# A change to a kernel

A Trainium2 kernel in Tile for eight cores. Each change is traced through the code before it is run; then its result is given, and at the end why.

## The inputs

From the reference program:

~~~python
D_MODEL = 1024
BATCH = 1
SEQ = 1024
DEPTH = 1
CHUNK = 64
Q_BLOCK = 128
A_HEADS = 8
A_HEAD_DIM = 64
A_WIDTH = A_HEADS * A_HEAD_DIM
IDX_HEADS = 8
IDX_DIM = 64
TOPK_MAX = 256
REL_BUCKETS = 32
REL_MAX_DIST = 128
B_WIDTH = 512
CONV_K = 31
PLE_DIM = 256
EPS = 1e-6
IN_SIZES = (A_WIDTH, A_WIDTH, A_WIDTH, A_WIDTH,
            IDX_HEADS * IDX_DIM, IDX_DIM, IDX_HEADS,
            2 * B_WIDTH, B_WIDTH,
            D_MODEL, D_MODEL)
IN_WIDTH = 4 * A_WIDTH + IDX_HEADS * IDX_DIM + IDX_DIM + IDX_HEADS + 3 * B_WIDTH + 2 * D_MODEL
kernel_name = "hybrid_dsa_conformer_gated_block"
_first_inputs = setup_float32
_narrow_inputs = setup_float32
~~~

## The kernel

This version passes the check below.

~~~python
import numpy as np
import ml_dtypes
import concourse.bass as bass
from concourse import mybir
ALL = ("core_a", "core_b", "hbm")
BF = mybir.dt.bfloat16
FH = mybir.dt.float16
F32 = mybir.dt.float32
ACTF = mybir.ActivationFunctionType
ALU = mybir.AluOpType
AX = mybir.AxisListType
GROUPS = [list(range(8))]
BIG = 1.0e30
NT = 16
TOPK = 256.0
def input_shard_spec():
    return {"x": (None, ALL, None), "p": (None, None, ALL, None)}
def _bucket_onehot():
    import math
    rel = np.arange(384) - 255
    half, max_exact = 16, 8
    base = np.where(rel > 0, half, 0)
    n = np.abs(rel)
    nf = np.maximum(n, 1).astype(np.float32)
    large = max_exact + (
        np.log(nf / np.float32(max_exact)).astype(np.float32)
        / np.float32(math.log(128 / max_exact))
        * np.float32(half - max_exact)
    ).astype(np.int32)
    large = np.minimum(large, half - 1)
    b = base + np.where(n < max_exact, n, large)
    oh = np.zeros((32, 384), np.float32)
    oh[b, np.arange(384)] = 1.0
    oh[15] -= 1.0
    return oh.astype(ml_dtypes.bfloat16)
def kernel(tc, ins, outs):
    nc = tc.nc
    x, p, w_in = ins["x"], ins["p"], ins["w_in"]
    out = outs[0]
    V, S, G, T, Q = nc.vector, nc.scalar, nc.gpsimd, nc.tensor, nc.sync
    bf = lambda a: np.ascontiguousarray(a.astype(ml_dtypes.bfloat16))
    c_onehot = nc.inline_tensor(_bucket_onehot(), name="c_onehot")
    c_mask = nc.inline_tensor(
        bf(np.where(np.arange(1792) < 896, -BIG, 0.0)[None, :]), name="c_mask")
    pw2 = (1.0 + 2.0**-12) * (2.0 ** -np.arange(1, NT + 2))
    c_pow2 = nc.inline_tensor(np.tile(pw2.astype(np.float32), (128, 1)), name="c_pow2")
    koh = np.zeros((4, 8, 1024), np.float16)
    for h in range(8):
        koh[h % 4, h, :] = 1.0
    c_koh = nc.inline_tensor(koh, name="c_koh")
    with (
        tc.sbuf_pool(name="c", bufs=1) as C,
        tc.psum_pool(name="ps", bufs=4) as PS,
        tc.psum_pool(name="pb", bufs=2) as PB,
        tc.psum_pool(name="pa", bufs=1) as PA,
        tc.tile_pool(name="dr", bufs=1, space=bass.MemoryType.DRAM) as DR,
    ):
        def ps(shape, dt=F32):
            return PS.tile(shape, dt, name="psf", tag="psf")
        def pb_(shape, dt=F32):
            return PB.tile(shape, dt, name="psb", tag="psb")
        xo = C.tile([128, 1024], BF, name="xo")
        Q.dma_start(out=xo[:], in_=x[0, :, :])
        pid = nc.sync.partition_id()
        pidv = nc.vector.partition_id()
        pida = nc.scalar.partition_id()
        g8 = C.tile([8, 128], BF, name="g8")
        Q.dma_start(out=g8[:], in_=ins["norm_in_g"][0, :].rearrange("(k p) -> k p", p=128))
        w_kw = C.tile([128, 8, 72], BF, name="w_kw")
        kp = lambda ap: ap.rearrange("(k p) c -> p k c", p=128)
        Q.dma_start(out=w_kw[:], in_=kp(w_in[0, :, 2560:2632]))
        kT = C.tile([68, 8, 1024], FH, name="kT")
        onehot = C.tile([32, 384], BF, name="onehot")
        Q.dma_start(out=onehot[:], in_=c_onehot[:, :])
        rb = C.tile([32, 8], BF, name="rb")
        Q.dma_start(out=rb[:], in_=ins["rel_bias"][:, :])
        Q.dma_start(out=kT[64:68, :, :], in_=c_koh[:, :, :])
        cw = C.tile([33, 128], BF, name="cw")
        G.memset(cw[:], 0.0)
        for b in range(2):
            Q.dma_start(out=cw[1 - b : 32 - b, b * 64 : b * 64 + 64], in_=ins["conv_w"][0, :, 0, bass.ds(pid * 64, 64)])
            Q.dma_start(out=cw[32:33, b * 64 : b * 64 + 64], in_=ins["conv_b"][0:1, bass.ds(pid * 64, 64)])
        w_qi = C.tile([128, 8, 512], BF, name="w_qi", tag="w_qi")
        Q.dma_start(out=w_qi[:], in_=kp(w_in[0, :, 2048:2560]))
        def shard(dst, c0, n):
            Q.dma_start(out=dst, in_=kp(w_in[0, :, bass.ds(pid * n + c0, n)]))
        w_kv = C.tile([128, 8, 128], BF, name="w_kv")
        shard(w_kv[:, :, 0:64], 512, 64)
        shard(w_kv[:, :, 64:128], 1024, 64)
        maskb = C.tile([128, 1024], BF, name="maskb")
        Q.dma_start(out=maskb[:, 0:896], in_=c_mask[0:1, bass.ds(pid * 128, 896)].to_broadcast([128, 896]))
        pow2 = C.tile([128, NT + 1], F32, name="pow2")
        Q.dma_start(out=pow2[:], in_=c_pow2[:, :])
        dum = C.tile([128, 512], FH, name="dum")
        G.memset(dum[:], 0.0)
        mhalf = C.tile([128, 1], F32, name="mhalf")
        V.memset(mhalf[:], -0.5)
        ones = C.tile([128, 128], BF, name="ones")
        V.memset(ones[:], 1.0)
        ident = C.tile([128, 128], BF, name="ident")
        G.affine_select(ident[:], ones[:], pattern=[[-1, 128]], compare_op=ALU.is_equal, fill=0.0,
                        base=0, channel_multiplier=1)
        identh = C.tile([128, 128], FH, name="identh")
        V.tensor_copy(identh[:], ident[:])
        flip = C.tile([128, 128], BF, name="flip")
        G.affine_select(flip[:], ones[:], pattern=[[1, 128]], compare_op=ALU.is_equal, fill=0.0,
                        base=-127, channel_multiplier=1)
        ident4 = C.tile([128, 4, 128], BF, name="ident4")
        V.tensor_copy(ident4[:], ident[:].unsqueeze(1).to_broadcast([128, 4, 128]))
        V.memset(maskb[:, 896:1024], 0.0)
        V.memset(maskb[0:64, 960:1024], -BIG)
        acc = PA.tile([128, 1024], F32, name="acc", tag="acc")
        for _ in range(8):
            T.matmul(acc[:, 0:512], dum[:, 0:128], dum[:], start=True, stop=True)
        kix2 = C.tile([64, 16, 128], FH, name="kix2")
        hTall = C.tile([128, 8, 8, 128], FH, name="hTall")
        vv = C.tile([128, 8, 8, 66], FH, name="vv")
        crecv = C.tile([128, 8, 64], FH, name="crecv")
        grecv = C.tile([128, 8, 384], FH, name="grecv")
        cc_cm = tc.collective(
            replica_groups=GROUPS,
            shared_outs=[kix2[:], hTall[:], kT[0:64], vv[:], crecv[:], grecv[:]], sems=6)
        cc = cc_cm.__enter__()
        junk = C.tile([128, 1024], BF, name="junk")
        junka = C.tile([128, 1024], BF, name="junka")
        ss2 = C.tile([128, 2], F32, name="ss2")
        S.activation(junka[:, 0:512], xo[:, 0:512], ACTF.Square, accum_out=ss2[:, 0:1])
        V.tensor_tensor_reduce(junk[:, 512:1024], xo[:, 512:1024], xo[:, 512:1024], 1.0, 0.0,
                               ALU.mult, ALU.add, ss2[:, 1:2])
        ms = C.tile([128, 1], F32, name="ms")
        V.tensor_tensor(ms[:], ss2[:, 0:1], ss2[:, 1:2], ALU.add)
        V.tensor_scalar(ms[:], ms[:], 1.0 / 1024, 1e-6, ALU.mult, ALU.add)
        r_o = C.tile([128, 1], F32, name="r_o")
        G.tensor_tensor(r_o[:], ms[:], mhalf[:], ALU.pow)
        gT = C.tile([128, 8], F32, name="gT")
        pg = ps([128, 8], BF)
        T.transpose(pg[:], g8[:], ident[0:8, 0:8])
        S.copy(gT[:], pg[:])
        hn = C.tile([128, 1024], FH, name="hn")
        hT = C.tile([128, 8, 128], FH, name="hT")
        for half in range(2):
            sl = slice(half * 512, half * 512 + 512)
            V.tensor_scalar(hn[:, sl], xo[:, sl], r_o[:], None, ALU.mult)
            pt = ps([128, 4, 128], FH)
            for k in range(4):
                kk = half * 4 + k
                T.transpose(pt[:, k, :], hn[:, kk * 128 : kk * 128 + 128], identh[:])
            if half == 0:
                V.tensor_tensor(hT[:, 0:4, :], pt[:], gT[:, 0:4].unsqueeze(2).to_broadcast([128, 4, 128]), ALU.mult)
            else:
                for k in range(4):
                    S.mul(hT[:, 4 + k, :], pt[:, k, :], gT[:, 4 + k : 5 + k])
        for _ in range(2):
            T.matmul(acc[:, 0:512], hT[:, 0, :], dum[:], start=True, stop=True)
        pk = ps([64, 128])
        for k in range(8):
            T.matmul(pk[:], w_kw[:, k, 0:64], hT[:, k, :], start=(k == 0), stop=(k == 7))
        kix_my = C.tile([64, 128], FH, name="kix_my")
        V.tensor_copy(kix_my[:], pk[:])
        for d in range(2):
            with tc.high_priority():
                cc.remote_dma_broadcast_einops(kix2[:, d * 8 : d * 8 + 8, :], kix_my[:], remote_sem=cc.sems[0],
                                               repeat="R p f -> S p R f")
        cc.wait_inc(cc.sems[0], 32, acquire=[kix2[:]])
        with tc.high_priority():
            cc.remote_dma_broadcast_einops(hTall[:], hT[:], remote_sem=cc.sems[1], repeat="R p k f -> S p R k f")
        cc.wait_inc(cc.sems[1], 16, acquire=[hTall[:]])
        pw = ps([128, 8])
        for k in range(8):
            T.matmul(pw[:], hT[:, k, :], w_kw[:, k, 64:72], start=(k == 0), stop=(k == 7))
        wabs = C.tile([128, 8], F32, name="wabs")
        S.activation(wabs[:], pw[:], ACTF.Abs)
        wsg = C.tile([128, 8], F32, name="wsg")
        V.tensor_scalar(wsg[:], pw[:], 0.0, 2.0, ALU.is_ge, ALU.mult)
        V.tensor_scalar(wsg[:], wsg[:], -1.0, None, ALU.add)
        wmx = C.tile([128, 1], F32, name="wmx")
        V.tensor_reduce(wmx[:], wabs[:], AX.X, ALU.max)
        V.tensor_scalar(wmx[:], wmx[:], 1e-30, 64.0, ALU.max, ALU.mult)
        V.reciprocal(wmx[:], wmx[:])
        V.tensor_scalar(wabs[:], wabs[:], wmx[:], None, ALU.mult)
        dsg = C.tile([128, 8, 128], FH, name="dsg")
        for h in range(8):
            V.tensor_scalar(dsg[:, h, :], identh[:], wsg[:, h : h + 1], None, ALU.mult)
        qix = C.tile([128, 4, 128], FH, name="qix")
        for _ in range(2):
            T.matmul(acc[:, 0:512], hT[:, 7, :], dum[:], start=True, stop=True)
        pq = ps([128, 4, 128])
        for m in range(4):
            for k in range(8):
                T.matmul(pq[:, m, :], w_qi[:, k, m * 128 : m * 128 + 128], hT[:, k, :],
                         start=(k == 0), stop=(k == 7))
        S.copy(qix[:, 0:2], pq[:, 0:2])
        V.tensor_copy(qix[:, 2:4], pq[:, 2:4])
        for _ in range(6):
            T.matmul(acc[:, 0:512], qix[:, 0, :], dum[:], start=True, stop=True)
        kixr = C.tile([128, 8, 128], FH, name="kixr")
        for n in range(2):
            V.tensor_copy(kixr[0:64, n * 4 : n * 4 + 4], kix2[:, bass.ds(pidv + 1 + 4 * n, 4), :])
            S.copy(kixr[64:128, n * 4 : n * 4 + 4], kix2[:, bass.ds(pida + 1 + 4 * n, 4), :])
        def gate(dst, after):
            G.tensor_copy(dst, after)
        def wload(src, kt, c0, n, name, after, tag=None):
            t = C.tile([128, kt, n], BF, name=name, tag=tag or name)
            if after is not None:
                gate(t[0:1, 0, 0:1], after)
            Q.dma_start(out=t[:], in_=kp(src[0, :, c0 : c0 + n]))
            return t
        g1 = kix2[0:1, 15, 0:1]
        w_gl = C.tile([128, 8, 128], BF, name="w_gl")
        gate(w_gl[0:1, 0, 0:1], g1)
        shard(w_gl[:, :, 0:64], 2632, 64)
        shard(w_gl[:, :, 64:128], 2632 + 512, 64)
        w_q = wload(w_in, 8, 0, 512, "w_q", g1)
        w_gz = C.tile([128, 8, 384], BF, name="w_gz")
        gate(w_gz[0:1, 0, 0:1], g1)
        shard(w_gz[:, :, 0:128], 4168, 128)
        shard(w_gz[:, :, 128:256], 5192, 128)
        shard(w_gz[:, :, 256:320], 1536, 64)
        shard(w_gz[:, :, 320:384], 3656, 64)
        cwT = C.tile([128, 34], F32, name="cwT")
        pcw = ps([128, 34], BF)
        T.transpose(pcw[:, 0:33], cw[:], ident[0:33, 0:33])
        S.copy(cwT[:, 0:33], pcw[:, 0:33])
        cwh = C.tile([128, 32], BF, name="cwh")
        gate(cwh[0:1, 0:1], g1)
        G.tensor_scalar(cwh[:], cwT[:, 0:32], 0.5, None, ALU.mult)
        dg = C.tile([128, 32, 64], BF, name="dg")
        for b in range(2):
            G.affine_select(dg[b * 64 : b * 64 + 64], cwh[b * 64 : b * 64 + 64].unsqueeze(2).to_broadcast([64, 32, 64]),
                            pattern=[[0, 32], [-1, 64]], compare_op=ALU.is_equal, fill=0.0, base=0,
                            channel_multiplier=1)
        rl = C.tile([128, 8, 1024], FH, name="rl", tag="big16")
        s = C.tile([128, 1024], F32, name="s")
        hi = C.tile([128, 2], F32, name="hi")
        nlo = C.tile([128, 2], F32, name="nlo")
        pend = []
        def score_sum(n, h):
            sl = slice(n * 512, n * 512 + 512)
            T.matmul(acc[:, sl], dsg[:, h, :], rl[:, h, sl], start=(h == 0), stop=(h == 7))
        for n in range(2):
            sl = slice(n * 512, n * 512 + 512)
            for hp in range(4):
                pds = [(pb_ if (n * 4 + hp) % 3 == 2 else ps)([128, 512]) for _ in range(2)]
                for b in range(2):
                    T.matmul(pds[b][:], qix[b * 64 : b * 64 + 64, hp, :], kixr[b * 64 : b * 64 + 64, n * 4 : n * 4 + 4, :],
                             start=True, stop=True)
                S.activation(rl[:, 2 * hp, sl], pds[0][:], ACTF.Relu, scale=wabs[:, 2 * hp : 2 * hp + 1])
                V.tensor_scalar(rl[:, 2 * hp + 1, sl], pds[1][:], 0.0, wabs[:, 2 * hp + 1 : 2 * hp + 2], ALU.max, ALU.mult)
                pend.append((n, 2 * hp))
                pend.append((n, 2 * hp + 1))
                while len(pend) > 4:
                    score_sum(*pend.pop(0))
            if n == 0:
                continue
            while pend:
                score_sum(*pend.pop(0))
        for n in range(2):
            sl = slice(n * 512, n * 512 + 512)
            V.tensor_tensor_reduce(s[:, sl], acc[:, sl], maskb[:, sl], 1.0, -3e38, ALU.add, ALU.max, hi[:, n : n + 1])
            V.tensor_tensor_reduce(junk[:, sl], maskb[:, sl], acc[:, sl], 1.0, -3e38, ALU.subtract, ALU.max,
                                   nlo[:, n : n + 1])
        with tc.high_priority():
            hi1 = C.tile([128, 1], F32, name="hi1")
            nlo1 = C.tile([128, 1], F32, name="nlo1")
            V.tensor_tensor(hi1[:], hi[:, 0:1], hi[:, 1:2], ALU.max)
            V.tensor_tensor(nlo1[:], nlo[:, 0:1], nlo[:, 1:2], ALU.max)
            rng = C.tile([128, 1], F32, name="rng")
            V.tensor_tensor(rng[:], hi1[:], nlo1[:], ALU.add)
            wid = C.tile([128, NT + 1], F32, name="wid")
            V.tensor_scalar(wid[:], pow2[:], rng[:], None, ALU.mult)
            slk = C.tile([128, 1], F32, name="slk")
            V.scalar_tensor_tensor(slk[:], rng[:], 2.0**-13, nlo1[:], ALU.mult, ALU.add)
            nslk = C.tile([128, 1], F32, name="nslk")
            V.tensor_scalar(nslk[:], slk[:], -1.0, None, ALU.mult)
            one = lambda name: C.tile([128, 1], F32, name=name, bufs=3)
            e = wid[:, 0:1]
            ub = nslk
            for i in range(NT):
                last = i == NT - 1
                c1, e2, ub2 = one("c1"), one("e"), one("ub")
                V.scalar_tensor_tensor(junk[:], s[:], e, ub[:].to_broadcast([128, 1024]), ALU.subtract, ALU.is_ge,
                                       accum_out=c1[:])
                V.scalar_tensor_tensor(ub2[:], e, ub[:], wid[:, i : i + 1] if last else wid[:, i + 1 : i + 2],
                                       ALU.add, ALU.subtract)
                V.tensor_scalar(e2[:], c1[:], TOPK - 0.5, wid[:, i : i + 1], ALU.is_ge, ALU.mult)
                e, ub = e2[:], ub2
            t1 = one("t1")
            V.tensor_tensor(t1[:], e, ub[:], ALU.add)
            M = C.tile([128, 1024], BF, name="M")
            V.tensor_scalar(M[:], s[:], t1[:], -BIG, ALU.is_lt, ALU.mult)
        kmy = C.tile([64, 16, 128], FH, name="kmy")
        vT = C.tile([64, 8, 128], FH, name="vT")
        vmy = C.tile([128, 16, 66], FH, name="vmy")
        G.memset(vmy[:, :, 64:66], 2.0)
        for n in range(2):
            pp = ps([128, 4, 128])
            for k in range(8):
                T.matmul(pp[:], w_kv[:, k, :], hTall[:, n * 4 : n * 4 + 4, k, :], start=(k == 0), stop=(k == 7))
            S.copy(kmy[:, n * 4 : n * 4 + 4, :], pp[0:64])
            G.tensor_copy(kmy[:, 8 + n * 4 : 12 + n * 4, :], kmy[:, n * 4 : n * 4 + 4, :])
            S.copy(vT[:, n * 4 : n * 4 + 4, :], pp[64:128])
        pv = ps([128, 8, 64], FH)
        for r in range(8):
            T.transpose(pv[:, r, :], vT[:, r, :], identh[0:64, 0:64])
        S.copy(vmy[:, 0:8, 0:64], pv[:])
        G.tensor_copy(vmy[:, 8:16, 0:64], vmy[:, 0:8, 0:64])
        def windows(t, n, step):
            ap = t[:, 1:9, 0:step]
            return bass.AP(ap.tensor, ap.offset, [list(ap.ap[0]), [step, 8], [1, n]])
        with tc.high_priority():
            cc.remote_dma_broadcast_einops(kT[0:64], windows(kmy, 1024, 128), remote_sem=cc.sems[2],
                                           rearrange="R p S f -> S p R f")
        cc.wait_inc(cc.sems[2], 16, acquire=[kT[0:64]])
        with tc.high_priority():
            cc.remote_dma_broadcast_einops(vv[:].rearrange("p h a f -> p h (a f)"), windows(vmy, 528, 66),
                                           remote_sem=cc.sems[3], rearrange="R p S f -> S p R f")
        cc.wait_inc(cc.sems[3], 16, acquire=[vv[:]])
        tab = C.tile([8, 384], BF, name="tab")
        pbt = ps([8, 384])
        T.matmul(pbt[:], rb[:], onehot[:], start=True, stop=True)
        S.copy(tab[:], pbt[:])
        tabd = DR.tile([8, 384], BF, name="tabd")
        Q.dma_start(out=tabd[:], in_=tab[:])
        Hk = C.tile([128, 8, 256], BF, name="Hk")
        win = tabd[:, 0:256]
        Q.dma_start(out=Hk[:], in_=bass.AP(win.tensor, win.offset, [[1, 128], [384, 8], [1, 256]]))
        qT = [C.tile([68, 4, 128], BF, name=f"qT{g}") for g in range(2)]
        pq2 = ps([128, 4, 128])
        for m in range(4):
            for k in range(8):
                T.matmul(pq2[:, m, :], w_q[:, k, m * 128 : m * 128 + 128], hT[:, k, :],
                         start=(k == 0), stop=(k == 7))
        for g in range(2):
            for b in range(2):
                S.mul(qT[g][0:64, b:4:2, :], pq2[b * 64 : b * 64 + 64, 2 * g : 2 * g + 2, :], 0.125)
        u2 = C.tile([128, 528], BF, name="u2")
        G.memset(u2[:, 0:15], 0.0)
        for n in range(2):
            pu = pb_([128, 512])
            for k in range(8):
                T.matmul(pu[:], w_gl[:, k, :], hTall[:, n * 4 : n * 4 + 4, k, :], start=(k == 0), stop=(k == 7))
            th = C.tile([64, 256, 2], FH, name="th", bufs=2)
            S.activation(th[:], pu[64:128].rearrange("p (a b) -> p a b", b=2), ACTF.Tanh, scale=0.5)
            lin = C.tile([64, 256, 2], FH, name="lin", bufs=2)
            S.copy(lin[:], pu[0:64].rearrange("p (a b) -> p a b", b=2))
            G.tensor_tensor(th[:], th[:], lin[:], ALU.mult)
            for b in range(2):
                G.tensor_tensor(u2[b * 64 : b * 64 + 64, 15 + n * 256 : 271 + n * 256], th[:, :, b], lin[:, :, b], ALU.add)
        kblk = lambda rows, h, jj: kT[0:rows, h, jj * 128 : jj * 128 + 128]
        Lb = C.tile([128, 8, 1024], BF, name="Lb", tag="big16")
        def logits(h):
            for n in range(2):
                pl = ps([128, 512])
                T.matmul(pl[:], qT[h // 4][0:64, h % 4, :], kT[0:64, h, n * 512 : n * 512 + 512],
                         start=True, stop=(n == 0))
                if n == 1:
                    T.matmul(pl[:, 256:512], flip[:], Hk[:, h, :], start=False, stop=True)
                S.copy(Lb[:, h, n * 512 : n * 512 + 512], pl[:])
        for h in range(4):
            logits(h)
        g2 = vmy[0:1, 15, 0:1]
        w_bb = wload(ins["w_branch_b"], 4, 0, 1024, "w_bb", g2)
        po = C.tile([128, 256], BF, name="po")
        Q.dma_start(out=po[:], in_=p[0, 0, :, :])
        w_pp = wload(ins["w_ple_proj"], 2, 0, 1024, "w_pp", g2)
        def bload(name, n, after, tag=None):
            t = C.tile([128, n], BF, name="b_" + name, tag=tag or "b_" + name)
            if after is not None:
                gate(t[0:1, 0:1], after)
            src = ins[name]
            src = src[0:1, :] if len(src.shape) == 2 else src[None, :]
            Q.dma_start(out=t[:], in_=src.to_broadcast([128, n]))
            return t
        ln_g = bload("conv_ln_g", 512, g2)
        ln_b = bload("conv_ln_b", 512, g2)
        w_ba = wload(ins["w_branch_a"], 4, 0, 1024, "w_ba", g2, "w_qi")
        w_o = wload(ins["w_out"], 8, 0, 1024, "w_o", g2)
        g_ple = bload("ple_norm_g", 1024, g2, "w_kv")
        def transpose_to(src, n, name, alloc):
            d = C.tile([128, n, 128], FH, name=name, tag={"mT": "hT", "h2T": "kixr"}.get(name, name))
            for a in range(0, n, 4):
                pt = alloc([128, 4, 128], FH)
                for k in range(4):
                    T.transpose(pt[:, k, :], src[:, (a + k) * 128 : (a + k) * 128 + 128], identh[:])
                (S.copy if a == 0 else V.tensor_copy)(d[:, a : a + 4, :], pt[:])
            return d
        def rowmm(lT, nk, w, n, alloc):
            pm = alloc([128, 512])
            for k in range(nk):
                T.matmul(pm[:], lT(k), w[:, k, n * 512 : n * 512 + 512], start=(k == 0), stop=(k == nk - 1))
            return pm
        pc = pb_([128, 512])
        for d in range(16):
            T.matmul(pc[:], dg[:, 2 * d : 2 * d + 2, :].rearrange("p a c -> p (a c)"), u2[:, d : d + 512],
                     start=(d == 0), stop=(d == 15))
        cT = C.tile([128, 512, 2], FH, name="cT")
        G.memset(cT[:], 0.0)
        for b in range(2):
            S.activation(cT[b * 64 : b * 64 + 64, :, 1 - b], pc[b * 64 : b * 64 + 64], ACTF.Identity,
                         bias=cwT[b * 64 : b * 64 + 64, 32:33])
        fold = C.tile([128, 64], FH, name="fold")
        for b in range(2):
            G.tensor_copy(fold[b * 64 : b * 64 + 64], identh[b * 64 : b * 64 + 64, b * 64 : b * 64 + 64])
        pct = pb_([128, 8, 64])
        for r in range(8):
            T.matmul(pct[:, r, :], cT[:, r * 64 : r * 64 + 64, :].rearrange("p m a -> p (m a)"), fold[:], start=True, stop=True)
        csend = C.tile([128, 8, 64], FH, name="csend")
        S.copy(csend[:], pct[:])
        with tc.high_priority():
            cc.remote_dma_broadcast_einops(crecv[:], csend[:], remote_sem=cc.sems[4],
                                           rearrange="R p S f -> S p R f")
        cc.wait_inc(cc.sems[4], 16, acquire=[crecv[:]])
        for h in range(4, 8):
            logits(h)
        gsend = C.tile([128, 8, 384], FH, name="gsend")
        for rp in range(4):
            pgt = pb_([128, 2, 256])
            for r in range(2):
                for k in range(8):
                    T.matmul(pgt[:, r, :], hTall[:, 2 * rp + r, k, :], w_gz[:, k, 0:256], start=(k == 0), stop=(k == 7))
            S.activation(gsend[:, 2 * rp : 2 * rp + 2, 0:256], pgt[:], ACTF.Tanh, scale=0.5)
        for rp in range(2):
            pgt = pb_([128, 4, 128])
            for r in range(4):
                for k in range(8):
                    T.matmul(pgt[:, r, :], hTall[:, 4 * rp + r, k, :], w_gz[:, k, 256:384], start=(k == 0), stop=(k == 7))
            S.copy(gsend[:, 4 * rp : 4 * rp + 4, 256:384], pgt[:])
        with tc.high_priority():
            cc.remote_dma_broadcast_einops(grecv[:], gsend[:], remote_sem=cc.sems[5], rearrange="R p S f -> S p R f")
        cc.wait_inc(cc.sems[5], 16, acquire=[grecv[:]])
        cc_cm.__exit__(None, None, None)
        w_pg = wload(ins["w_ple_gate"], 8, 0, 1024, "w_pg", None, "hTall")
        g_fin = bload("final_norm_g", 1024, None, "w_gl")
        with tc.high_priority():
            mx = C.tile([128, 8], F32, name="mx")
            PT = [C.tile([128, 8, 4, 128], FH, name=f"PT{g}", tag=("w_q", "PT1")[g]) for g in range(2)]
            am = C.tile([128, 512], FH, name="am")
            nmx = C.tile([128, 8], BF, name="nmx")
            pos = []
            for g in range(2):
                for hh_ in range(4):
                    h = g * 4 + hh_
                    V.tensor_tensor_reduce(junk[:], Lb[:, h, :], M[:], 1.0, -3e38, ALU.add, ALU.max, mx[:, h : h + 1])
                V.tensor_scalar(nmx[:, g * 4 : g * 4 + 4], mx[:, g * 4 : g * 4 + 4], -1.0, None, ALU.mult)
                pm = ps([4, 128], BF)
                T.transpose(pm[:], nmx[:, g * 4 : g * 4 + 4], ident[:])
                V.tensor_copy(qT[g][64:68, :, :], pm[:].unsqueeze(1).to_broadcast([4, 4, 128]))
                for jj in range(8):
                    pS = ps([128, 4, 128])
                    T.matmul(pS[:], M[:, jj * 128 : jj * 128 + 128], ident4[:], start=True, stop=False)
                    for hh_ in range(4):
                        h = g * 4 + hh_
                        if jj >= 6:
                            T.matmul(pS[:, hh_, :], Hk[:, h, jj * 128 - 768 : jj * 128 - 640], flip[:], start=False, stop=False)
                        T.matmul(pS[:, hh_, :], kblk(68, h, jj), qT[g][0:68, hh_, :], start=False, stop=(hh_ == 3))
                    S.activation(PT[g][:, jj], pS[:], ACTF.Exp)
                po_ = PA.tile([128, 4, 66], F32, name=f"po{g}", tag="acc")
                for hh_ in range(4):
                    h = g * 4 + hh_
                    for jj in range(8):
                        T.matmul(po_[:, hh_, :], PT[g][:, jj, hh_, :],
                                 vv[:, h, jj, :],
                                 start=(jj == 0), stop=(jj == 7))
                pos.append(po_)
                if g == 0:
                    om = C.tile([128, 4, 66], F32, name="om")
                    V.tensor_copy(om[:], po_[:])
                    pos[0] = om
        pTt = C.tile([128, 2, 128], BF, name="pTt")
        ptt = pb_([128, 2, 128], BF)
        for k in range(2):
            T.transpose(ptt[:, k, :], po[:, k * 128 : k * 128 + 128], ident[:])
        S.copy(pTt[:], ptt[:])
        e = C.tile([128, 1024], FH, name="e", tag="maskb")
        for n in range(2):
            S.mul(e[:, n * 512 : n * 512 + 512], rowmm(lambda k: pTt[:, k, :], 2, w_pp, n, pb_)[:], 0.5)
        cs = C.tile([128, 512], F32, name="cs", tag="hn")
        crf = crecv[:].rearrange("p a b -> p (a b)")
        st = C.tile([128, 6], F32, name="st")
        V.bn_stats(st[:], crf)
        mv = C.tile([128, 2], F32, name="mv")
        V.bn_aggr(mv[:], st[:])
        lv = C.tile([128, 1], F32, name="lv")
        V.tensor_scalar(lv[:], mv[:, 1:2], 1e-6, None, ALU.add)
        lr = C.tile([128, 1], F32, name="lr")
        G.tensor_tensor(lr[:], lv[:], mhalf[:], ALU.pow)
        V.scalar_tensor_tensor(cs[:], crf, mv[:, 0:1], ln_g[:], ALU.subtract, ALU.mult)
        V.scalar_tensor_tensor(cs[:], cs[:], lr[:], ln_b[:], ALU.mult, ALU.add)
        tcs = C.tile([128, 512], FH, name="tcs")
        S.activation(tcs[:], cs[:], ACTF.Tanh, scale=0.5)
        V.scalar_tensor_tensor(cs[:], tcs[:], 1.0, cs[:], ALU.add, ALU.mult)
        def silu2(c0, name):
            z = C.tile([128, 8, 64], FH, name=name)
            src = grecv[:, :, c0 : c0 + 64]
            S.activation(z[:], src, ACTF.Tanh, scale=0.5)
            V.scalar_tensor_tensor(z[:], z[:], 1.0, src, ALU.add, ALU.mult)
            return z[:].rearrange("p a b -> p (a b)")
        zb = silu2(320, "zb")
        za = silu2(256, "za")
        cz = C.tile([128, 512], FH, name="cz", tag="csend")
        V.scalar_tensor_tensor(cz[:], cs[:], 0.25, zb, ALU.mult, ALU.mult)
        tga = grecv[:, :, 0:128]
        tgb = grecv[:, :, 128:256]
        czT = transpose_to(cz, 4, "czT", pb_)
        yb = C.tile([128, 8, 128], FH, name="yb")
        for n in range(2):
            sl = slice(n * 4, n * 4 + 4)
            pyb = rowmm(lambda k: czT[:, k, :], 4, w_bb, n, pb_)
            V.scalar_tensor_tensor(yb[:, sl, :], tgb[:, sl, :], 1.0, pyb[:].rearrange("p (a b) -> p a b", b=128),
                                   ALU.add, ALU.mult)
        for g in range(2):
            pog = pos[g]
            rc = C.tile([128, 4], F32, name=f"rc{g}")
            V.reciprocal(rc[:], pog[:, :, 64])
            zz = C.tile([128, 4, 64], F32, name="zz", bufs=2)
            V.tensor_tensor(zz[:], za[:, g * 256 : g * 256 + 256].rearrange("p (h d) -> p h d", d=64),
                            rc[:].unsqueeze(2).to_broadcast([128, 4, 64]), ALU.mult)
            V.tensor_tensor(am[:, g * 256 : g * 256 + 256].rearrange("p (h d) -> p h d", d=64),
                            zz[:], pog[:, :, 0:64], ALU.mult)
        flat = lambda ap: ap.rearrange("p a b -> p (a b)")
        def tr_half(src, d, n):
            pt = ps([128, 4, 128], FH)
            for k in range(4):
                T.transpose(pt[:, k, :], src[:, (n * 4 + k) * 128 : (n * 4 + k) * 128 + 128], identh[:])
            S.copy(d[:, n * 4 : n * 4 + 2, :], pt[:, 0:2])
            V.tensor_copy(d[:, n * 4 + 2 : n * 4 + 4, :], pt[:, 2:4])
        def square_mm(lT, w):
            pm = [ps([128, 512]) for n in range(2)]
            for kh in range(2):
                for n in range(2):
                    for k in range(kh * 4, kh * 4 + 4):
                        T.matmul(pm[n][:], lT[:, k, :], w[:, k, n * 512 : n * 512 + 512], start=(k == 0), stop=(k == 7))
            return pm
        def rstd2(ss, name):
            m_ = C.tile([128, 1], F32, name=name + "m")
            V.tensor_tensor(m_[:], ss[:, 0:1], ss[:, 1:2], ALU.add)
            V.tensor_scalar(m_[:], m_[:], 1.0 / 1024, 1e-6, ALU.mult, ALU.add)
            r = C.tile([128, 1], F32, name=name)
            G.tensor_tensor(r[:], m_[:], mhalf[:], ALU.pow)
            return r
        rs = C.tile([128, 1], F32, name="rs")
        V.tensor_scalar(rs[:], r_o[:], 1.0, None, ALU.min)
        rsi = C.tile([128, 1], F32, name="rsi")
        V.reciprocal(rsi[:], rs[:])
        G.tensor_scalar(rsi[:], rsi[:], 0.5, None, ALU.mult)
        aT = C.tile([128, 4, 128], FH, name="aT")
        tr_half(am, aT, 0)
        mg = C.tile([128, 1024], FH, name="mg", tag="hn")
        yg = C.tile([128, 8, 128], FH, name="yg", tag="dg")
        mT = C.tile([128, 8, 128], FH, name="mT", tag="hT")
        for n in range(2):
            sl = slice(n * 4, n * 4 + 4)
            pya = rowmm(lambda k: aT[:, k, :], 4, w_ba, n, ps)
            V.scalar_tensor_tensor(yg[:, sl, :], tga[:, sl, :], 1.0, pya[:].rearrange("p (a b) -> p a b", b=128), ALU.add, ALU.mult)
            V.tensor_tensor(mg[:, n * 512 : n * 512 + 512], flat(yg[:, sl, :]), flat(yb[:, sl, :]), ALU.add)
            tr_half(mg, mT, n)
        x2 = C.tile([128, 1024], F32, name="x2", tag="s")
        x2e = C.tile([128, 1024], F32, name="x2e", tag="kmy")
        h2 = C.tile([128, 1024], FH, name="h2", tag="dsg")
        h2T = C.tile([128, 8, 128], FH, name="h2T", tag="kixr")
        ssx = C.tile([128, 2], F32, name="ssx")
        pm = square_mm(mT, w_o)
        for n in range(2):
            sl = slice(n * 512, n * 512 + 512)
            V.scalar_tensor_tensor(x2[:, sl], pm[n][:], 0.5, xo[:, sl], ALU.mult, ALU.add)
            V.scalar_tensor_tensor(h2[:, sl], x2[:, sl], rs[:], g_ple[:, sl], ALU.mult, ALU.mult)
            S.activation(junka[:, sl], x2[:, sl], ACTF.Square, accum_out=ssx[:, n : n + 1])
            tr_half(h2, h2T, n)
            G.tensor_tensor(x2e[:, sl], x2[:, sl], e[:, sl], ALU.add)
        r2 = rstd2(ssx, "r2")
        rt = C.tile([128, 1], F32, name="rt")
        G.tensor_tensor(rt[:], r2[:], rsi[:], ALU.mult)
        tg = C.tile([128, 1024], FH, name="tg", tag="vT")
        x3 = C.tile([128, 1024], F32, name="x3", tag="kix2")
        ssy = C.tile([128, 2], F32, name="ssy")
        pm = square_mm(h2T, w_pg)
        x3g = C.tile([128, 1024], F32, name="x3g", tag="s")
        for n in range(2):
            sl = slice(n * 512, n * 512 + 512)
            S.activation(tg[:, sl], pm[n][:], ACTF.Tanh, scale=rt[:])
            V.tensor_tensor(tg[:, sl], tg[:, sl], e[:, sl], ALU.mult)
            V.tensor_tensor(x3[:, sl], x2e[:, sl], tg[:, sl], ALU.add)
            S.activation(junka[:, sl], x3[:, sl], ACTF.Square, accum_out=ssy[:, n : n + 1])
            V.tensor_tensor(x3g[:, sl], x3[:, sl], g_fin[:, sl], ALU.mult)
        r3 = rstd2(ssy, "r3")
        yo = C.tile([128, 1024], BF, name="yo", tag="M")
        S.mul(yo[:, 0:384], x3g[:, 0:384], r3[:])
        V.tensor_scalar(yo[:, 384:1024], x3g[:, 384:1024], r3[:], None, ALU.mult)
        ya = C.tile([128, 8, 1024], BF, name="ya", tag="big16")
        with tc.collective(replica_groups=GROUPS, shared_outs=[ya[:]], sems=1) as cc2:
            cc2.remote_dma_broadcast_einops(ya[:], yo[:], remote_sem=cc2.sems[0], repeat="R p f -> S p R f")
            cc2.wait_inc(cc2.sems[0], 16, acquire=[ya[:]])
        Q.dma_start(out=out[0].rearrange("(r p) f -> p r f", p=128), in_=ya[:])
~~~

## The check

Each version is built for the chip and then run in the instruction-level simulator with its race detector on. The run must end, and the outputs must be finite and agree with the reference within bounds. A version can fail by a data race, a semaphore race, a deadlock, NaN or inf, wrong values, a read of memory that it has not written, or a refusal by the build. The simulator fills memory that was never written with NaN and refuses most reads of bytes that still belong to an earlier tile. Tile gives a tile its slot at its first write; tiles of one tag take their slots in the order in which the code first writes them, while other ready work may be reordered; a deadlock over slots is found when the kernel is built.

## Change 1, to the kernel above

~~~diff
--- before.py
+++ after.py
@@ -2,6 +2,7 @@
 import ml_dtypes
 import concourse.bass as bass
 from concourse import mybir
+from concourse.replica_groups import get_cc_xor_peer_info
 ALL = ("core_a", "core_b", "hbm")
 BF = mybir.dt.bfloat16
 FH = mybir.dt.float16
@@ -70,16 +71,6 @@
         kp = lambda ap: ap.rearrange("(k p) c -> p k c", p=128)
         Q.dma_start(out=w_kw[:], in_=kp(w_in[0, :, 2560:2632]))
         kT = C.tile([68, 8, 1024], FH, name="kT")
-        onehot = C.tile([32, 384], BF, name="onehot")
-        Q.dma_start(out=onehot[:], in_=c_onehot[:, :])
-        rb = C.tile([32, 8], BF, name="rb")
-        Q.dma_start(out=rb[:], in_=ins["rel_bias"][:, :])
-        Q.dma_start(out=kT[64:68, :, :], in_=c_koh[:, :, :])
-        cw = C.tile([33, 128], BF, name="cw")
-        G.memset(cw[:], 0.0)
-        for b in range(2):
-            Q.dma_start(out=cw[1 - b : 32 - b, b * 64 : b * 64 + 64], in_=ins["conv_w"][0, :, 0, bass.ds(pid * 64, 64)])
-            Q.dma_start(out=cw[32:33, b * 64 : b * 64 + 64], in_=ins["conv_b"][0:1, bass.ds(pid * 64, 64)])
         w_qi = C.tile([128, 8, 512], BF, name="w_qi", tag="w_qi")
         Q.dma_start(out=w_qi[:], in_=kp(w_in[0, :, 2048:2560]))
         def shard(dst, c0, n):
@@ -91,6 +82,11 @@
         Q.dma_start(out=maskb[:, 0:896], in_=c_mask[0:1, bass.ds(pid * 128, 896)].to_broadcast([128, 896]))
         pow2 = C.tile([128, NT + 1], F32, name="pow2")
         Q.dma_start(out=pow2[:], in_=c_pow2[:, :])
+        onehot = C.tile([32, 384], BF, name="onehot")
+        Q.dma_start(out=onehot[:], in_=c_onehot[:, :])
+        rb = C.tile([32, 8], BF, name="rb")
+        Q.dma_start(out=rb[:], in_=ins["rel_bias"][:, :])
+        Q.dma_start(out=kT[64:68, :, :], in_=c_koh[:, :, :])
         dum = C.tile([128, 512], FH, name="dum")
         G.memset(dum[:], 0.0)
         mhalf = C.tile([128, 1], F32, name="mhalf")
@@ -217,18 +213,12 @@
         shard(w_gz[:, :, 128:256], 5192, 128)
         shard(w_gz[:, :, 256:320], 1536, 64)
         shard(w_gz[:, :, 320:384], 3656, 64)
-        cwT = C.tile([128, 34], F32, name="cwT")
-        pcw = ps([128, 34], BF)
-        T.transpose(pcw[:, 0:33], cw[:], ident[0:33, 0:33])
-        S.copy(cwT[:, 0:33], pcw[:, 0:33])
-        cwh = C.tile([128, 32], BF, name="cwh")
-        gate(cwh[0:1, 0:1], g1)
-        G.tensor_scalar(cwh[:], cwT[:, 0:32], 0.5, None, ALU.mult)
-        dg = C.tile([128, 32, 64], BF, name="dg")
+        cw = C.tile([33, 128], BF, name="cw")
+        G.memset(cw[:], 0.0)
+        gate(cw[0:1, 64:65], g1)
         for b in range(2):
-            G.affine_select(dg[b * 64 : b * 64 + 64], cwh[b * 64 : b * 64 + 64].unsqueeze(2).to_broadcast([64, 32, 64]),
-                            pattern=[[0, 32], [-1, 64]], compare_op=ALU.is_equal, fill=0.0, base=0,
-                            channel_multiplier=1)
+            Q.dma_start(out=cw[1 - b : 32 - b, b * 64 : b * 64 + 64], in_=ins["conv_w"][0, :, 0, bass.ds(pid * 64, 64)])
+            Q.dma_start(out=cw[32:33, b * 64 : b * 64 + 64], in_=ins["conv_b"][0:1, bass.ds(pid * 64, 64)])
         rl = C.tile([128, 8, 1024], FH, name="rl", tag="big16")
         s = C.tile([128, 1024], F32, name="s")
         hi = C.tile([128, 2], F32, name="hi")
@@ -333,6 +323,17 @@
         for g in range(2):
             for b in range(2):
                 S.mul(qT[g][0:64, b:4:2, :], pq2[b * 64 : b * 64 + 64, 2 * g : 2 * g + 2, :], 0.125)
+        cwT = C.tile([128, 34], F32, name="cwT")
+        pcw = ps([128, 34], BF)
+        T.transpose(pcw[:, 0:33], cw[:], ident[0:33, 0:33])
+        S.copy(cwT[:, 0:33], pcw[:, 0:33])
+        cwh = C.tile([128, 32], BF, name="cwh")
+        G.tensor_scalar(cwh[:], cwT[:, 0:32], 0.5, None, ALU.mult)
+        dg = C.tile([128, 32, 64], BF, name="dg")
+        for b in range(2):
+            G.affine_select(dg[b * 64 : b * 64 + 64], cwh[b * 64 : b * 64 + 64].unsqueeze(2).to_broadcast([64, 32, 64]),
+                            pattern=[[0, 32], [-1, 64]], compare_op=ALU.is_equal, fill=0.0, base=0,
+                            channel_multiplier=1)
         u2 = C.tile([128, 528], BF, name="u2")
         G.memset(u2[:, 0:15], 0.0)
         for n in range(2):
@@ -584,10 +585,22 @@
             V.tensor_tensor(x3g[:, sl], x3[:, sl], g_fin[:, sl], ALU.mult)
         r3 = rstd2(ssy, "r3")
         yo = C.tile([128, 1024], BF, name="yo", tag="M")
-        S.mul(yo[:, 0:384], x3g[:, 0:384], r3[:])
-        V.tensor_scalar(yo[:, 384:1024], x3g[:, 384:1024], r3[:], None, ALU.mult)
         ya = C.tile([128, 8, 1024], BF, name="ya", tag="big16")
-        with tc.collective(replica_groups=GROUPS, shared_outs=[ya[:]], sems=1) as cc2:
-            cc2.remote_dma_broadcast_einops(ya[:], yo[:], remote_sem=cc2.sems[0], repeat="R p f -> S p R f")
-            cc2.wait_inc(cc2.sems[0], 16, acquire=[ya[:]])
-        Q.dma_start(out=out[0].rearrange("(r p) f -> p r f", p=128), in_=ya[:])
+        ones_in = lambda mask: bin(mask).count("1")
+        with tc.collective(replica_groups=GROUPS, shared_outs=[ya[:]], sems=2) as cc2:
+            S.mul(yo[:, 0:512], x3g[:, 0:512], r3[:])
+            V.tensor_scalar(yo[:, 512:1024], x3g[:, 512:1024], r3[:], None, ALU.mult)
+            for arm in tc.SwitchCoreId([mybir.EngineType.Pool], n=128):
+                r = arm.logical % 8
+                to = get_cc_xor_peer_info(arm.logical, r)
+                for n in range(2):
+                    sl = slice(n * 512, n * 512 + 512)
+                    cc2.remote_dma(ya[:, r, sl], yo[:, sl], remote_sem=cc2.sems[n], pid=to.peer_pid,
+                                   routing_id=to.peer_routing_id, dma_engine_mask=to.peer_dma_mask)
+                total = sum(ones_in(get_cc_xor_peer_info(arm.logical + q, q).peer_dma_mask) for q in range(8)) if r == 0 else 0
+                for n in range(2):
+                    if total:
+                        cc2.wait_inc(cc2.sems[n], total, acquire=[ya[:, :, n * 512 : n * 512 + 512]])
+        for n in range(2):
+            sl = slice(n * 512, n * 512 + 512)
+            Q.dma_start(out=out[0, :, sl].rearrange("(r p) f -> p r f", p=128), in_=ya[:, :, sl])
~~~

### Trace

1. Hunks in order.
 - Import of `get_cc_xor_peer_info`.
 - `onehot`, `rb` and the `kT[64:68]` load move below `pow2`; the `cw` memset and loads leave this place.
 - `cw` reappears after the `w_gz` shards, with a gate on `cw[0:1, 64:65]`; the `cwT`/`cwh`/`dg` block leaves.
 - That block returns after the `qT` scaling, without the `cwh` gate; it touches a `psf` slot, `cwT`, `cwh` and `dg`.
 - The tail: `yo` is written in 512/512 halves inside `cc2`, `sems=2`, and the broadcast becomes one `remote_dma` pair per `SwitchCoreId` arm. `wait_inc` stands under a condition, and there are two output DMAs from `ya` (tag `big16`).

2. Do the moved loads still precede their readers? `onehot` and `rb` are read by `T.matmul(pbt[:], rb[:], onehot[:], ...)`, far below. `kT[64:68]` is read by `kblk(68, h, jj)`, later still. The load stays ahead of `tc.collective`, whose shared part is `kT[0:64]`, so the rows are disjoint. Each reader has its writer under the same name.

3. Does the gate byte corrupt `cw`? `G.memset(cw[:], 0.0)` clears 33 rows, then `gate` puts a `kix2` value at row 0, column 64. Trip b=0 loads rows 1..31, columns 0..63, and row 32. Trip b=1 loads rows 0..30, columns 64..127, which includes row 0 column 64, and row 32. What stays zero is row 0 columns 0..63 and row 31 columns 64..127, as before. The overwrite by `cw[1 - b : 32 - b, ...]` at b=1 closes it. The gate is a GpSimd copy from SBUF to SBUF, fp16 to bf16, with no PSUM operand.

4. The gate reads `kix2[0:1, 15, 0:1]`, after `cc.wait_inc(cc.sems[0], 32, acquire=[kix2[:]])`. Could the moved load block Sync for ever? The `w_gl`, `w_q` and `w_gz` loads just above hang on the same `g1`, and the `kix2` send needs only `hT` and `w_kw`, both loaded earlier. There is no cycle.

5. The moved `cwT` block. `cwh` loses its gate, but `G.tensor_scalar(cwh[:], cwT[:, 0:32], ...)` writes all 32 columns from `cwT`, which `S.copy` filled in columns 0..32. `dg` is filled by two `affine_select` calls of 64 partitions each. Its first reader is the `pc` loop, below the `logits` calls, so the writer still comes first. `yg` with tag `dg` comes much later, so the tag order is unchanged.

6. `pcw` now takes a `psf` slot after `pq2`. There are four `psf` slots; the holder is freed by `S.copy(cwT[:, 0:33], ...)`, and that copy needs only the transpose, hence the `cw` DMA. The next holders are the `pl` tiles of `logits`. None of them must finish before `pcw`. Banks: four `psf`, two `psb` and a 4 KiB `acc` make eight, unchanged.

7. Tail, `yo`. `yo` has tag `M` and is first written by `S.mul(yo[:, 0:512], ...)`. The last readers of `M` are the `pS` matmuls and the maxima, all upstream of `x3g`. Columns 0..511 and 512..1023 cover 1024, so both `yo[:, sl]` sends are fully written.

8. Who receives? Run the arms. `r = arm.logical % 8` and `to = get_cc_xor_peer_info(arm.logical, r)`. By its name, and by the counting line `get_cc_xor_peer_info(arm.logical + q, q)`, the peer is the logical number XOR the second argument. Core 0: r=0, peer 0, writes `ya[:, 0, sl]` on itself. Core 3: 3 XOR 3 = 0, writes `ya[:, 3, sl]` on core 0. Core 7: 7 XOR 7 = 0, writes `ya[:, 7, sl]` on core 0. So core 0 gets all eight slices and cores 1..7 get none. The old line `cc2.remote_dma_broadcast_einops(ya[:], yo[:], ...)` delivered to every core.

9. Are the semaphores right on core 0? The old wait was 16 for eight senders, two increments each. `total` sums the mask bits over q=0..7 for exactly those senders. If each mask has two bits the total is 16, which matches the old constant; the mask values are not printed. `sems[0]` counts only the left halves and `sems[1]` only the right, so one half cannot fill the other's count. The Trainium skill, on DMA completion semaphores, says only the full count means that all the data has landed; the full sum is waited for. Core 0 closes.

10. Is the self-send at r=0 legal? Its helper call has mask 0 and returns a routing id and DMA mask. The helper's body is not printed, so no fault is placed there.

11. Cores 1..7. `total` is 0 when `r != 0`, so `if total:` emits no wait, and step 8 gives them no incoming bytes. The output loop stands outside the arms: `Q.dma_start(out=out[0, :, sl]..., in_=ya[:, :, sl])` runs on all eight cores. What does core 3 read? `ya` has tag `big16`, formerly `rl` then `Lb`. No local instruction writes `ya`, not even slice 3. The bytes are those of `Lb`, written by `S.copy(Lb[:, h, ...], pl[:])`. Could `shared_outs=[ya[:]]` count as a write? It gives the tile its place for arriving data, but on core 3 nothing arrives, so no value is put there.

12. Does anything spare those reads? It would help if only core 0's result were compared, or if the ownership of bytes were settled for the whole program rather than per core. No output spec is printed. Yet the check refuses the read itself, before any comparison, when bytes still belong to an earlier tile. On cores 1..7 all of `ya`, 16 KiB in each of 128 partitions, is in that state.

13. Other tail hazards. Could a send reach core 0 while `Lb` is still being read there? The collective's entry is what holds peers until `shared_outs` is free, and `Lb`'s last reader is upstream of `yo`. The two output DMAs write disjoint columns of `out`. Dtypes are bf16 on both sides, so no cast arises, and the sends come from `yo` in SBUF.

14. Weighing. The moved weights, gates and slots hold, and core 0's gather counts come out. What remains is the output DMA on cores 1..7, which on every schedule takes `ya` bytes that still belong to `Lb`. The forecast is a refusal of that read. The doubt is whether ownership is tracked per core and whether the other cores' outputs matter; the gather to core 0 looks intended, which leaves real room for a pass.

Verdict before the run: it reads memory that it has not written, or goes out of bounds (chance of passing: 42 in 100).

### Result

The version read memory that it had not written, or went out of bounds.

~~~text
concourse.bass_interp.WorkerFailure: Worker process crashed during simulation: 2 (exit code 1), 3 (exit code 1), 5 (exit code 1), 8 (exit code 1)
Worker 2 raised RuntimeError: Attempt to read data for sbuf tensor ya_1314 (id: 181) accessed memory that's potentially conflicting with
- Lb_633 (line 351, id: 122)
(The other workers' errors are in this exception's `raised`, and on stderr.)
~~~

## Trying a fix

Step 11 of the trace found this: cores with nonzero `r` receive nothing, yet all cores run the output DMA, so `ya_1314` is read over bytes of `Lb_633`. A repair can confine the output read to the receiving arm; that keeps the gather to core 0.

~~~diff
--- before.py
+++ after.py
@@ -601,6 +601,5 @@
                 for n in range(2):
                     if total:
-                        cc2.wait_inc(cc2.sems[n], total, acquire=[ya[:, :, n * 512 : n * 512 + 512]])
-        for n in range(2):
-            sl = slice(n * 512, n * 512 + 512)
-            Q.dma_start(out=out[0, :, sl].rearrange("(r p) f -> p r f", p=128), in_=ya[:, :, sl])
+                        sl = slice(n * 512, n * 512 + 512)
+                        cc2.wait_inc(cc2.sems[n], total, acquire=[ya[:, :, sl]])
+                        G.dma_start(out=out[0, :, sl].rearrange("(r p) f -> p r f", p=128), in_=ya[:, :, sl])
~~~

Only an arm with `r == 0` now reads `ya`, and each read waits for that arm's count on its half's semaphore. The DMA is issued from Pool, the engine the switch covers. The new risk is that cores 1 to 7 leave `out` unwritten: if the check compares every core's output, this second fault now shows. The gather form of the change makes a comparison of core 0 alone plausible, so a pass is somewhat likelier than not. Chance of passing: 60 in 100.

The patched version passed the check.

The pass confirms that confining the output read to the receiving arm removes the refused read, and that the check does not need the output writes of cores 1 to 7; the patched version was not run on a chip. It cures the fault and keeps the gather. It gives up issuing the output from Sync. Sending both halves to all eight cores would also fill `ya`, but would give up the gather.

## Why change 1 failed

The rule that decides the case is the check's refusal to read bytes that still belong to an earlier tile, stated with the check. A count that the join pads on the other cores keeps them from hanging, but brings no data. Before the change, `cc2.remote_dma_broadcast_einops(ya[:], yo[:], ...)` filled `ya` on every core, so an output DMA on all of them was covered.

On a chip, those cores would likely copy stale logits to their `out`. Whether that harms core 0's result depends on `out`'s placement, which is not printed.

The trace in hindsight. Steps 8 and 11 decided it. Step 4 has one false detail, "`hT` and `w_kw`, both loaded earlier": `w_kw` is loaded, but `hT` is computed from `xo` through transposes; the closure holds. Step 5 puts the `pc` loop "below the `logits` calls"; it stands below the first four only, and those for `h` 4 to 7 come after it, but the writers of `dg` still precede it. Step 8 rested on the helper's name and the counting line, step 9's match with the old constant on mask widths not printed, and step 13 on an unprinted property of the collective's entry. The first result answers step 12's doubt about ownership: the read itself is refused on the cores that were not filled. The pass of the patched version answers the other one: the check does not need the output writes of those cores.

To carry over. When a broadcast to all cores becomes a gather to one, check each later read of the destination tile on the cores that no longer receive: it must be confined to the receiving core or another writer must fill the tile there.
